# A change to a kernel

A Trainium2 kernel in Tile. Each change is traced through the code before it is run; then its result is given, and at the end why.

## The inputs

From the reference program:

~~~python
D_MODEL = 1024
BATCH = 1
SEQ = 128
DEPTH = 1
DEC_BATCH = 1
DEC_SEQ = 1024
PAST_LEN = 128
GRID_W = 64
POOL_GROUPS = 4
POOL_GROUP_WIDTH = 128
POOL_WIDTH = POOL_GROUPS * POOL_GROUP_WIDTH
POOL_WINDOWS = (2, 4, 8, 16)
LRU_WIDTH = D_MODEL
LRU_HEADS = 16
LRU_HEAD_DIM = LRU_WIDTH // LRU_HEADS
CONV_WIDTH = 4
CONV_LEFT = 2
LRU_C = 8.0
N_EXPERTS = 16
EXPERT_FF = 2048
CAPACITY_FACTOR = 2
N_MOD = 6
IN_WIDTH = POOL_WIDTH + LRU_WIDTH + 2 * D_MODEL
EPS = 1e-6
kernel_name = 'hybrid_pool_rglru_ecmoe_diffusion_step'
_drawn_inputs = setup_inputs
def setup_inputs(seed: int = 0) -> dict:
    key = jax.random.key(seed)
    ks = jax.random.split(key, 32)
    f32 = jnp.float32
    D, P, R, H, Dh, E, F = D_MODEL, POOL_WIDTH, LRU_WIDTH, LRU_HEADS, LRU_HEAD_DIM, N_EXPERTS, EXPERT_FF
    def nrm(k, shape, s):
        return jax.random.normal(k, shape, f32) * s
    a0 = jax.random.uniform(ks[19], (DEPTH, 2, R), f32, 0.9, 0.999)
    return {
        'x_prompt': nrm(ks[0], (BATCH, SEQ, D), 1.0),
        'x_sample': nrm(ks[1], (DEC_BATCH, DEC_SEQ, D), 1.0),
        'state_lru': nrm(ks[2], (DEC_BATCH, DEPTH, 2, R), 0.5),
        'c': nrm(ks[3], (DEC_BATCH, D), 1.0),
        'c_ctx': nrm(ks[4], (D,), 1.0),
        'norm1_g': 1.0 + nrm(ks[5], (DEPTH, D), 0.02),
        'norm2_g': 1.0 + nrm(ks[6], (DEPTH, D), 0.02),
        'final_g': 1.0 + nrm(ks[7], (D,), 0.02),
        'w_mod': nrm(ks[8], (DEPTH, D, N_MOD * D), 0.5 * D ** -0.5),
        'b_mod': nrm(ks[9], (DEPTH, N_MOD * D), 0.02),
        'w_in': nrm(ks[10], (DEPTH, D, IN_WIDTH), D ** -0.5),
        'pool_w': nrm(ks[11], (DEPTH, POOL_GROUPS, POOL_GROUP_WIDTH, POOL_GROUP_WIDTH), POOL_GROUP_WIDTH ** -0.5),
        'pool_scale': 1.0 + nrm(ks[12], (DEPTH, P), 0.02),
        'conv_w': nrm(ks[13], (DEPTH, CONV_WIDTH, R), CONV_WIDTH ** -0.5),
        'conv_b': nrm(ks[14], (DEPTH, R), 0.02),
        'lru_wr': nrm(ks[15], (DEPTH, 2, H, Dh, Dh), Dh ** -0.5),
        'lru_br': nrm(ks[16], (DEPTH, 2, R), 0.02),
        'lru_wi': nrm(ks[17], (DEPTH, 2, H, Dh, Dh), Dh ** -0.5),
        'lru_bi': nrm(ks[18], (DEPTH, 2, R), 0.02),
        'lru_lambda': jnp.log(a0) - jnp.log1p(-a0),
        'w_br_pool': nrm(ks[20], (DEPTH, P, D), P ** -0.5),
        'w_br_lru': nrm(ks[21], (DEPTH, R, D), R ** -0.5),
        'w_out': nrm(ks[22], (DEPTH, D, D), D ** -0.5),
        'router_w': nrm(ks[23], (DEPTH, D, E), D ** -0.5),
        'exp_w1': nrm(ks[24], (DEPTH, E, D, F), D ** -0.5),
        'exp_w3': nrm(ks[25], (DEPTH, E, D, F), D ** -0.5),
        'exp_w2': nrm(ks[26], (DEPTH, E, F, D), F ** -0.5),
    }
def setup_inputs(seed=0):
    import zlib
    import numpy as np
    out = dict(_drawn_inputs(seed))
    spreads = {}
    factors = {'state_lru': 6.698,
     'norm1_g': 3.91,
     'norm2_g': 8.0,
     'final_g': 7.812,
     'pool_scale': 8.0,
     'lru_br': 8.0,
     'lru_bi': 7.358,
     'conv_b': 3.486}
    for name, (base, spread) in spreads.items():
        noise = np.random.default_rng([zlib.crc32(name.encode()), seed]).standard_normal(out[name].shape)
        drawn = base * np.exp(spread * noise) if base else spread * noise
        out[name] = jnp.asarray(drawn.astype(out[name].dtype))
    for name, factor in factors.items():
        out[name] = (out[name] * factor).astype(out[name].dtype)
    return out
~~~

## The kernel

This version passes the check below. Parts that the changes do not touch are left out, as marked.

~~~python
from contextlib import ExitStack
import concourse.bass as bass
import concourse.tile as tile
from concourse import mybir
from concourse._compat import with_exitstack
from concourse.masks import make_identity
F32 = mybir.dt.float32
F32R = mybir.dt.float32r
BF16 = mybir.dt.bfloat16
I32 = mybir.dt.int32
U32 = mybir.dt.uint32
AF = mybir.ActivationFunctionType
OP = mybir.AluOpType
AX = mybir.AxisListType
PSUM = bass.MemoryType.PSUM
DRAM = bass.MemoryType.DRAM
P = 128
D = 1024
KD = D // P
SP = 128
SL = 1024
T = SP + SL
NT = T // P
CH = 384
NCH = T // CH
PW = 512
KP = PW // P
E = 16
FF = 2048
KF = FF // P
CAP = 128
PCAP = 16
S = CAP + PCAP
EPS = 1e-6
LW = 1161
LT = 1158
LL = 130
GW = 64
WINDOWS = (2, 4, 8, 16)
@with_exitstack
def hybrid_step_kernel(ctx: ExitStack, tc: tile.TileContext, x_prompt, x_sample, state_lru, c, c_ctx,
                       norm1_g, norm2_g, final_g, w_mod, b_mod, w_in, pool_w, pool_scale, conv_w, conv_b,
                       lru_wr, lru_br, lru_wi, lru_bi, lru_lambda, w_br_pool, w_br_lru, w_out, router_w,
                       exp_w1, exp_w3, exp_w2, y_prompt, y_sample, new_state):
    nc = tc.nc
    V, A, G, PE, SY = nc.vector, nc.scalar, nc.gpsimd, nc.tensor, nc.sync
    def x_rows(i):
        return x_prompt[0] if i == 0 else x_sample[0, (i - 1) * P:i * P, :]
    const = ctx.enter_context(tc.tile_pool(name="const", bufs=1))
    dram = ctx.enter_context(tc.tile_pool(name="dram", bufs=1, space=DRAM))
    tpp = ctx.enter_context(tc.tile_pool(name="tpp", bufs=2, space=PSUM))
    ctx.enter_context(tc.manual_schedule())
    def tp_tile():
        return tpp.tile([P, 512], F32, name="tp")
    yh_d = dram.tile([KD, P, T], F32R, name="yh_d")
    yl_d = dram.tile([KD, P, T], F32R, name="yl_d")
    m_d = dram.tile([KD, P, T], F32, name="m_d")
    g2_d = dram.tile([KD, P, T], F32, name="g2_d")
    rows_d = dram.tile([8, D], F32, name="rows_d")
# ... lines 60 to 66 stand in the diff
    ini = pst.enter_context(tc.tile_pool(name="ini", bufs=1))
    par_a = ini.tile([P, P], F32, name="par_a")
    par_b = ini.tile([P, P], F32, name="par_b")
    def flat(ap, n):
        return bass.AP(tensor=ap.tensor, offset=ap.offset, ap=[[P, n], [1, P]])
    IA, ofs = {}, 0
    for nm, ap, n in (("c", c, 8), ("ctx", c_ctx, 8), ("n1", norm1_g, 8), ("n2", norm2_g, 8),
                                     ("cw", conv_w, 32), ("cb", conv_b, 8), ("br", lru_br, 16),
                                     ("bi", lru_bi, 16), ("lam", lru_lambda, 16)):
        IA[nm] = ofs
        A.dma_start(par_a[ofs:ofs + n], flat(ap, n))
        ofs += n
    n_a = ofs
    IB, ofs = {}, 0
    for nm, ap, n in (("state", state_lru, 16), ("bm", b_mod, 48), ("ps", pool_scale, 4)):
        IB[nm] = ofs
        A.dma_start(par_b[ofs:ofs + n], flat(ap, n))
        ofs += n
    n_b = ofs
    ident = const.tile([P, P], F32, name="ident")
# ... lines 87 to 114 stand in the diff
    l_a = ini.tile([P, 16], F32, name="l_a")
    l_e = ini.tile([P, 16], F32, name="l_e")
    l_z = ini.tile([P, 16], F32, name="l_z")
    l_q = ini.tile([P, 16], F32, name="l_q")
    def softplus():
        A.activation(l_a, lamc, AF.Abs)
        A.activation(l_e, l_a, AF.Exp, scale=-1.0)
        V.tensor_scalar(l_z, l_e, 2.0, None, op0=OP.add)
        V.reciprocal(l_z, l_z)
        V.tensor_tensor(l_z, l_e, l_z, op=OP.mult)
        V.tensor_tensor(l_q, l_z, l_z, op=OP.mult)
        V.tensor_scalar(l_a, l_q, 1.0 / 17.0, 1.0 / 15.0, op0=OP.mult, op1=OP.add)
        for n in (13, 11, 9, 7, 5, 3, 1):
            V.tensor_tensor(l_a, l_a, l_q, op=OP.mult)
            V.tensor_scalar(l_a, l_a, 1.0 / n, None, op0=OP.add)
        V.tensor_tensor(l_a, l_a, l_z, op=OP.mult)
        V.tensor_scalar(l_e, lamc, -1.0, 0.0, op0=OP.mult, op1=OP.max)
        V.scalar_tensor_tensor(l_a, l_a, 2.0, l_e, op0=OP.mult, op1=OP.add)
        V.tensor_scalar(pk, l_a, 8.0, None, op0=OP.mult)
        V.tensor_scalar(nk, l_a, -8.0, None, op0=OP.mult)
    def rms(ss, tag, n):
        v = const.tile([P, n], F32, name=f"rv_{tag}")
        r = const.tile([P, n], F32, name=f"rr_{tag}")
        q = const.tile([P, n], F32, name=f"rq_{tag}")
        def go(s):
            V.tensor_scalar(v[:, s], ss[:, s], 1.0 / D, EPS, op0=OP.mult, op1=OP.add)
            A.activation(r[:, s], v[:, s], AF.Sqrt)
            V.reciprocal(q[:, s], r[:, s])
            V.tensor_tensor(q[:, s], q[:, s], v[:, s], op=OP.mult)
            V.tensor_tensor(q[:, s], q[:, s], r[:, s], op=OP.add)
            V.tensor_scalar(q[:, s], q[:, s], 0.5, None, op0=OP.mult)
            V.reciprocal(r[:, s], q[:, s])
        return r, go
    modc = const.tile([P, 3, 2, 16], F32, name="modc")
    s1 = const.tile([P, 2, KD], F32, name="s1")
    modcol = const.tile([P, 8, KD], F32, name="modcol")
    st_c = const.tile([P, 2, KD], F32, name="st_c")
    ss1 = const.tile([P, NT], F32, name="ss1")
    ss2 = const.tile([P, NT], F32, name="ss2")
    ss3 = const.tile([P, NT], F32, name="ss3")
    rs1, go1 = rms(ss1, "a", NT)
    rs2, go2 = rms(ss2, "b", NT)
    rs3, go3 = rms(ss3, "c", NT)
    pa = ExitStack()
    acc = pa.enter_context(tc.tile_pool(name="acc", bufs=2, space=PSUM))
    def acc_tile():
        return acc.tile([P, 3, 512], F32, name="a3")
    def split(raw):
        hi = wp.tile([P, 1024], F32R, name="hi")
        lo = wp.tile([P, 1024], F32R, name="lo")
        sh = list(raw.shape[1:])
        h, l = hi, lo
        if len(sh) == 2:
            h = hi[:, :sh[0] * sh[1]].rearrange("p (a b) -> p a b", a=sh[0])
            l = lo[:, :sh[0] * sh[1]].rearrange("p (a b) -> p a b", a=sh[0])
        A.copy(h, raw)
# ... lines 171 to 177 stand in the diff
        PE.matmul(out, wlo, xhi, start=False, stop=last)
    hn_hi = big.tile([P, KD, T], F32R, name="hn_hi", tag="H1")
    hn_lo = big.tile([P, KD, T], F32R, name="hn_lo", tag="H2")
    wm = w_mod[0]
    pmod = ExitStack()
    mrp = pmod.enter_context(tc.tile_pool(name="mrp", bufs=1, side="right"))
    def mod_cols(g, a0, na, mrow):
        t = tp_tile()
        for a in range(na):
            PE.transpose(t[:, 4 * a:4 * a + 4], mrow[:, a * P:(a + 1) * P], ident[:4, :4])
        tv = t[:, :4 * na].rearrange("p (a r) -> p a r", r=4)
        bm = col_b[:, IB["bm"] + g * 16 + a0:IB["bm"] + g * 16 + a0 + na]
        mtmp = mrp.tile([P, na, 2], F32, name="mtmp", bufs=2)
        V.tensor_tensor(mtmp, tv[:, :, 0:2], bm[:, :, None].to_broadcast([P, na, 2]), op=OP.add)
        V.tensor_tensor(modc[:, g, :, a0:a0 + na].rearrange("p z a -> p a z"), tv[:, :, 2:4], mtmp, op=OP.add)
# ... lines 193 to 239 stand in the diff
            dense_chunk(a3, w, kt, xh, xl, ch)
        return a3
    p0 = ExitStack()
    xsp = p0.enter_context(tc.tile_pool(name="xsp", bufs=1))
    xs = xsp.tile([P, NT, D], F32, name="xs")
    junk = xsp.tile([P, D], F32, name="junk")
    wraw = []
    def load_wm(q):
        r = xsp.tile([P, 1024], F32, name="wraw", bufs=7)
        SY.dma_start(r, wm[(q // 2) * P:(q // 2 + 1) * P, (q % 2) * 1024:(q % 2 + 1) * 1024])
        wraw.append(r)
    def load_x(i):
        SY.dma_start(xs[:, i, :], x_rows(i))
# ... lines 253 to 293 stand in the diff
        if n % 2:
            V.tensor_copy(mrow[:, n * 512:(n + 1) * 512], src)
        else:
            A.copy(mrow[:, n * 512:(n + 1) * 512], src)
    mod_cols(0, 0, 16, mrow)
# ... lines 299 to 319 stand in the diff
    spl.pop(("v", 0))
    spl.pop(("v", 1))
    softplus()
# ... lines 323 to 329 stand in the diff
    for a, b in ((0, 2), (LL, LL + 2), (1156, LW)):
        G.memset(vpad[:, a:b], 0.0)
    graw = lp.tile([P, 4, P], F32, name="graw")
    G.memset(graw, 0.0)
    LR = {}
# ... lines 335 to 341 stand in the diff
        A.copy(vpad[:, 132:132 + 256], a3[:, 0, SP:CH])
        A.copy(vpad[:, 388:388 + 768].rearrange("p (a b) -> p a b", a=2), a3[:, 1:3, :CH])
    def conv(j):
        vc = lp.tile([P, LT], F32, name="vc", bufs=2)
        V.tensor_scalar(vc, vpad[:, 2:2 + LT], ca("cw", 16 + j), ca("cb", j), op0=OP.mult, op1=OP.add)
        for k, o in ((0, 0), (1, 1), (3, 3)):
            V.scalar_tensor_tensor(vc, vpad[:, o:o + LT], ca("cw", 8 * k + j), vc, op0=OP.mult, op1=OP.add)
        vhi = lp.tile([P, LT], F32R, name="vhi")
        vlo = lp.tile([P, LT], F32R, name="vlo")
        V.tensor_copy(vhi, vc)
        G.tensor_tensor(vlo, vc, vhi.bitcast(F32), op=OP.subtract)
        ghi = lp.tile([P, 4, P], F32R, name="ghi")
        glo = lp.tile([P, 4, P], F32R, name="glo")
        V.tensor_copy(ghi, graw)
        V.tensor_tensor(glo, graw, ghi.bitcast(F32), op=OP.subtract)
        if j + 1 < KD:
            load_gates(j + 1)
        LR[j] = (vc, vhi, vlo, ghi, glo)
    def gates(j):
        vc, vhi, vlo, ghi, glo = LR[j]
        gt = []
        for m in range(4):
            a3 = acc_tile()
# ... lines 365 to 371 stand in the diff
        tt = []
        for z in range(2):
            t = lp.tile([P, LT], F32, name="lt", bufs=2)
            A.activation(t, gt[z], AF.Tanh, scale=pk[:, 8 * z + j:8 * z + j + 1])
# ... lines 376 to 389 stand in the diff
                o, aa, uu = (t[:, a:b] for t in (tt[z], gt[z], gt[2 + z]))
                if z:
                    o, aa, uu = o[:, ::-1], aa[:, ::-1], uu[:, ::-1]
                V.tensor_tensor_scan(o, aa, uu, init, op0=OP.mult, op1=OP.add)
# ... lines 394 to 400 stand in the diff
            V.tensor_copy(yh[:, o:o + n], tt[0][:, a:b])
            G.tensor_tensor(yl[:, o:o + n], tt[0][:, a:b], yh[:, o:o + n].bitcast(F32), op=OP.subtract)
        G.dma_start(yh_d[j], yh)
        G.dma_start(yl_d[j], yl)
    ppk = ExitStack()
    pdp = ExitStack()
    pyh = ExitStack()
    PADL = 16 * 80
# ... lines 409 to 419 stand in the diff
        pool_sb["icp"] = icp = pp.tile([P, 4, P], F32, name="icp")
        for g, w in enumerate(WINDOWS):
            for t, n in ((icl, GW), (icp, P)):
                G.memset(t[:, g, :], 1.0 / w)
                for q in range(w // 2):
                    G.memset(t[:, g, q:q + 1], 1.0 / (q + w // 2))
                for q in range(n - w // 2 + 1, n):
                    G.memset(t[:, g, q:q + 1], 1.0 / (n - q + w // 2))
        pwr = pp.tile([P, 4, P], F32, name="pwr", tag="ph")
        G.dma_start(pwr, pool_w[0].rearrange("g c d -> c g d"))
        pool_sb["pwh"] = pwh = pp.tile([P, 4, P], F32R, name="pwh")
        pool_sb["pwl"] = pwl = pp.tile([P, 4, P], F32R, name="pwl")
        V.tensor_copy(pwh, pwr)
        V.tensor_tensor(pwl, pwr, pwh.bitcast(F32), op=OP.subtract)
    def pool_evac(g, a3):
        pp, ppad = pool_sb["pool"], pool_sb["pad"]
        lat = ppad[:, :PADL].rearrange("p (r c) -> p r c", c=80)[:, :, 8:8 + GW]
        pro = ppad[:, PADL + 8:PADL + 8 + SP]
        A.copy(pro, a3[:, 0, :SP])
        A.copy(lat[:, 0:4], a3[:, 0, SP:CH].rearrange("p (r c) -> p r c", c=GW))
        for q in range(2):
            A.copy(lat[:, 4 + 6 * q:10 + 6 * q], a3[:, 1 + q, :CH].rearrange("p (r c) -> p r c", c=GW))
        cur, a, b = ppad, 0, PADT
        bufs = [pp.tile([P, PADT], F32, name=f"pw{i}") for i in range(2)]
        for n in range(g + 1):
            nx = bufs[n % 2]
            l, r = (1, 0) if n == 0 else (1 << (n - 1), 1 << (n - 1))
            V.tensor_tensor(nx[:, a + l:b - r], cur[:, a:b - r - l], cur[:, a + l + r:b], op=OP.add)
            cur, a, b = nx, a + l, b - r
        pl = bufs[(g + 1) % 2][:, :T]
        cl = cur[:, :PADL].rearrange("p (r c) -> p r c", c=80)[:, :, 8:8 + GW]
        cp = cur[:, PADL + 8:PADL + 8 + SP]
        pll = pl[:, SP:].rearrange("p (r c) -> p r c", c=GW)
        icb = pool_sb["icl"][:, g, None, :].to_broadcast([P, 16, GW])
        V.tensor_tensor(pll, cl, icb, op=OP.mult)
        V.tensor_tensor(pll, pll, lat, op=OP.subtract)
        V.tensor_tensor(pl[:, :SP], cp, pool_sb["icp"][:, g, :], op=OP.mult)
        V.tensor_tensor(pl[:, :SP], pl[:, :SP], pro, op=OP.subtract)
        ph = pp.tile([P, T], F32R, name="ph", tag="ph")
        plo = pp.tile([P, T], F32R, name="plo")
        V.tensor_copy(ph, pl)
        V.tensor_tensor(plo, pl, ph.bitcast(F32), op=OP.subtract)
        pool_sb[g] = (pl, ph, plo)
    def pool_mm(g):
        pl, ph, plo = pool_sb[g]
        a3 = acc_tile()
        for ch in range(NCH):
            cs = slice(ch * CH, (ch + 1) * CH)
            mm3(a3[:, ch, :CH], pool_sb["pwh"][:, g, :], pool_sb["pwl"][:, g, :], ph[:, cs], plo[:, cs], True, True)
# ... lines 469 to 485 stand in the diff
            V.scalar_tensor_tensor(modcol[:, 2 + z, :], modc[:, 2, z, :8], 1.0, col_a[:, IA["n2"]:IA["n2"] + KD],
                                   op0=OP.add, op1=OP.mult)
            V.tensor_copy(modcol[:, 4 + z, :], modc[:, 1, z, 8:])
            V.tensor_copy(modcol[:, 6 + z, :], modc[:, 2, z, 8:])
        t = tp_tile()
        PE.transpose(t[:64, :P], modcol.rearrange("p a b -> p (a b)"), ident)
        mr = mrp.tile([64, P], F32, name="mr", bufs=1)
        A.copy(mr, t[:64, :P])
        SY.dma_start(rows_d.rearrange("r (j q) -> (r j) q", q=P), mr)
    def gate_evac(a3):
        g = sgp.tile([P, T], F32, name="sg")
        A.activation(g.rearrange("p (a b) -> p a b", a=3), a3[:, :, :CH], AF.Sigmoid)
# ... lines 498 to 508 stand in the diff
            v_evac(va[1])
# ... lines 510 to 522 stand in the diff
                cs = slice(ch * CH, (ch + 1) * CH)
                G.dma_start(y_lo[:, :, cs], yl_d[:, :, cs].rearrange("k p t -> p k t"))
# ... lines 525 to 533 stand in the diff
            a3 = dense(w, KP, pool_sb["yh"], pool_sb["yl"])
        elif kind == "bl":
            a3 = acc_tile()
            hi, lo = w
            for ch in range(NCH):
                cs = slice(ch * CH, (ch + 1) * CH)
                for k in range(KD):
                    PE.matmul(a3[:, ch, :CH], hi[:, k, :], y_hi[:, k, cs], start=k == 0, stop=False)
                    PE.matmul(a3[:, ch, :CH], lo[:, k, :], y_hi[:, k, cs], start=False, stop=False)
            for ch in range(NCH):
                cs = slice(ch * CH, (ch + 1) * CH)
                for k in range(KD):
                    PE.matmul(a3[:, ch, :CH], hi[:, k, :], y_lo[:, k, cs], start=False, stop=k == KD - 1)
        else:
            a3 = dense(w, KD, hn_hi, hn_lo)
        for f in late:
            f()
        late = []
# ... lines 552 to 565 stand in the diff
                y_hi = yhp.tile([P, KD, T], F32R, name="y_hi")
                for k in range(KD):
                    G.dma_start(y_hi[:, k, :], yh_d[k])
        elif kind == "g2":
            A.dma_start(g2_d[j], gate_evac(a3))
            gates(j)
        elif kind == "bp":
            gv = g1s[j].rearrange("p (a b) -> p a b", a=3)
            V.tensor_tensor(gv, gv, a3[:, :, :CH], op=OP.mult)
            G.dma_start(m_d[j], g1s.pop(j))
        else:
            g = sgp.tile([P, T], F32, name="sg")
            m = sgp.tile([P, T], F32, name="sg")
            G.dma_start(g, g2_d[j])
            G.dma_start(m, m_d[j])
            gv = g.rearrange("p (a b) -> p a b", a=3)
            V.tensor_tensor(gv, gv, a3[:, :, :CH], op=OP.mult)
            V.tensor_tensor(g, g, m, op=OP.add)
            A.copy(mg_hi[:, j, :], g)
            V.tensor_tensor(mg_lo[:, j, :], g, mg_hi[:, j, :].bitcast(F32), op=OP.subtract)
    t = tp_tile()
    PE.transpose(t[:16, :P], st_c.rearrange("p a b -> p (a b)"), ident)
    sto = sgp.tile([P, T], F32, name="sg")[:16, :P]
    A.copy(sto, t[:16, :P])
    SY.dma_start(new_state.rearrange("a b z (j q) -> (a b z j) q", q=P), sto)
    pyh.close()
    pa.close()
    wop = pyh.enter_context(tc.tile_pool(name="wop", bufs=1, reuse_waits="tile"))
    pw = ExitStack()
    acc2 = pw.enter_context(tc.tile_pool(name="acc2", bufs=6, space=PSUM))
    wo_hi = wop.tile([P, KD, D], F32R, name="wo_hi")
    wo_lo = big.tile([P, KD, D], F32R, name="wo_lo", tag="H1")
    wos = []
    for k in range(4):
        wos.append(raw_tile())
        SY.dma_start(wos[k], w_out[0, k * P:(k + 1) * P, :])
    for k in range(KD):
        for h in range(2):
            hs = slice(h * 512, (h + 1) * 512)
            A.copy(wo_hi[:, k, hs], wos[k][:, hs])
            (G if k % 4 == 3 else V).tensor_tensor(wo_lo[:, k, hs], wos[k][:, hs], wo_hi[:, k, hs].bitcast(F32),
                                                   op=OP.subtract)
        if k + 4 < KD:
            wos.append(raw_tile())
            SY.dma_start(wos[k + 4], w_out[0, (k + 4) * P:(k + 5) * P, :])
    pmod.close()
    wstk.close()
    route = ctx.enter_context(tc.tile_pool(name="route", bufs=1, side="right"))
    x2p = route.tile([P, D], F32, name="x2p")
    lg = route.tile([P, NT, E], F32, name="lg")
    aff = route.tile([E, T], F32, name="aff")
    ptk = ExitStack()
    tk = ptk.enter_context(tc.tile_pool(name="tk", bufs=2, side="right", reuse_waits="tile"))
# ... lines 619 to 621 left out
    SY.dma_start(rw, router_w[0].rearrange("(k p) e -> p k e", p=P))
    g1r = [tk.tile([P, D], F32, name=f"g1r{z}", bufs=1) for z in range(2)]
    mrows = {}
    def load_mrows(z):
        mrows[z] = (tk.tile([P, D], F32, name="s2r", bufs=1), tk.tile([P, D], F32, name="t2r", bufs=1))
        SY.dma_start(mrows[z][0], row(2 + z))
        SY.dma_start(mrows[z][1], row(4 + z))
    for z in range(2):
        SY.dma_start(g1r[z], row(z))
    load_mrows(0)
    x2s = {}
    def project(i, h):
        z = 1 if i else 0
        hs = slice(h * 512, (h + 1) * 512)
        if h == 0:
            x2s[i] = x2p if i == 0 else sgp.tile([P, T], F32, name="sg")[:, :D]
            SY.dma_start(x2s[i], x_rows(i))
        ps = acc2.tile([P, 512], F32, name="a2")
        ts = slice(i * P, (i + 1) * P)
# ... lines 641 to 643 left out
        V.tensor_tensor(tmp, ps, g1r[z][:, hs], op=OP.mult)
        V.tensor_tensor(x2s[i][:, hs], x2s[i][:, hs], tmp, op=OP.add)
    def mm3_t(out, xhi, xlo, whi, wlo, first, last):
        PE.matmul(out, xhi, whi, start=first, stop=False)
        PE.matmul(out, xlo, whi, start=False, stop=False)
        PE.matmul(out, xhi, wlo, start=False, stop=last)
    hns = {}
    def norm2(i):
# ... lines 652 to 654 left out
        A.activation(hn, x2, AF.Square, accum_out=ss2[:, i:i + 1])
        go2(slice(i, i + 1))
        V.scalar_tensor_tensor(hn, x2, rs2[:, i:i + 1], mrows[z][0], op0=OP.mult, op1=OP.mult)
        V.tensor_tensor(hn, hn, mrows[z][1], op=OP.add)
        if i == 0:
            load_mrows(1)
        else:
            SY.dma_start(x3_d[(i - 1) * P:i * P, :], x2)
        SY.dma_start(hn_d[i * P:(i + 1) * P, :], hn)
        hns[i] = hn
    def router(i):
        hn = hns.pop(i)
        ht = tk.tile([P, KD, P], F32, name="ht", bufs=1)
        for h in range(2):
            t = tp_tile()
            for k in range(4):
                PE.transpose(t[:, k * P:(k + 1) * P], hn[:, (4 * h + k) * P:(4 * h + k + 1) * P], ident)
            A.copy(ht[:, 4 * h:4 * h + 4, :], t.rearrange("p (a b) -> p a b", a=4))
        t = tp_tile()
        for k in range(KD):
            PE.matmul(t[:E, :P], rw[:, k, :], ht[:, k, :], start=k == 0, stop=k == KD - 1)
        lt = tk.tile([E, P], F32, name="lt2")
        A.copy(lt, t[:E, :P])
        t = tp_tile()
        PE.transpose(t[:, :E], lt, ident[:E, :E])
        A.copy(lg[:, i, :], t[:, :E])
    steps = [(0, 0), (1, 0)]
    for i in range(NT):
        steps.append((i, 1))
        if i + 2 < NT:
            steps.append((i + 2, 0))
    done = []
    for i, h in steps:
        project(i, h)
        if h == 1:
            if done:
                router(done.pop())
            norm2(i)
            done.append(i)
    router(done.pop())
    ptk.close()
    pw.close()
    pyh.close()
    pdp.close()
    psg.close()
    p1.close()
    sm = ctx.enter_context(tc.tile_pool(name="sm", bufs=1, side="right"))
    mx = sm.tile([P, NT], F32, name="mx")
    V.tensor_reduce(mx, lg, axis=AX.X, op=OP.max)
    V.tensor_tensor(lg, lg, mx[:, :, None].to_broadcast([P, NT, E]), op=OP.subtract)
    A.activation(lg, lg, AF.Exp)
    V.tensor_reduce(mx, lg, axis=AX.X, op=OP.add)
    V.reciprocal(mx, mx)
    V.tensor_tensor(lg, lg, mx[:, :, None].to_broadcast([P, NT, E]), op=OP.mult)
    for g in range(3):
        t = tp_tile()
        for q in range(3):
            PE.transpose(t[:E, q * P:(q + 1) * P], lg[:, 3 * g + q, :], ident)
        A.copy(aff[:, g * CH:(g + 1) * CH], t[:E, :CH])
# ... lines 714 to 719 left out
    def choose(a, val, idx, n):
        for r in range(n // 8):
            s = slice(8 * r, 8 * r + 8)
# ... lines 723 to 732 left out
    choose(aff[:, :SP], pval, pidx, PCAP)
    V.tensor_copy(pixf, pidx)
    for g in range(2):
        es = slice(8 * g, 8 * g + 8)
        A.dma_start(pgv[:, g:g + 1], pval[es])
        A.dma_start(pgf[:, g:g + 1], pixf[es])
    choose(aff[:, SP:], lval, lidx, CAP)
    V.tensor_copy(lixf, lidx)
    t = tp_tile()
    PE.transpose(t[:, :E], lval, ident[:E, :E])
    PE.transpose(t[:, E:2 * E], lixf, ident[:E, :E])
    V.tensor_copy(lgi, t[:, E:2 * E])
    V.tensor_scalar(lgn, t[:, E:2 * E], float(SP), None, op0=OP.add)
# ... lines 746 to 748 left out
    ep = pe.enter_context(tc.tile_pool(name="ep", bufs=1, reuse_waits="tile"))
    acc3 = pe.enter_context(tc.tile_pool(name="acc3", bufs=3, space=PSUM))
# ... lines 751 to 754 left out
    for e in range(E):
        for fb in range(4):
            for w in (exp_w1, exp_w3):
                for kh in range(2):
                    chunks.append(w[0, e, kh * 512:(kh + 1) * 512, fb * 512:(fb + 1) * 512])
        for db in range(2):
            for q in range(4):
                chunks.append(exp_w2[0, e, q * 512:(q + 1) * 512, db * 512:(db + 1) * 512])
    NC = len(chunks)
    RB, HB = 3, 6
    raw, hl = {}, {}
    def load_chunk(n):
        if n < NC:
            r = ep.tile([P, 4, 512], F32, name="raw", bufs=RB)
            SY.dma_start(r, chunks[n].rearrange("(k p) f -> p k f", p=P))
            raw[n] = r
    def split_chunk(n):
        if n >= NC:
            return
        r = raw.pop(n)
        hi = ep.tile([P, 4, 512], F32R, name="hi", bufs=HB)
        lo = ep.tile([P, 4, 512], BF16, name="lo", bufs=HB)
        A.copy(hi, r)
        V.tensor_tensor(lo[:, :3], r[:, :3], hi[:, :3].bitcast(F32), op=OP.subtract)
        G.tensor_tensor(lo[:, 3], r[:, 3], hi[:, 3].bitcast(F32), op=OP.subtract)
        hl[n] = (hi, lo)
        load_chunk(n + RB)
    def x_fetch(src, idx, tag="xg"):
        xg = ep.tile([P, D], F32, name="xg", tag=tag, bufs=2 if tag == "rows" else 1)
        G.indirect_dma_start(out=xg, out_offset=None, in_=src,
                             in_offset=bass.IndirectOffsetOnAxis(ap=idx, axis=0))
        return xg
    def to_cols(xg, dst):
        for h in range(2):
            t = tp_tile()
            for k in range(4):
                PE.transpose(t[:, k * P:(k + 1) * P], xg[:, (4 * h + k) * P:(4 * h + k + 1) * P], ident)
            A.copy(dst[:, 4 * h:4 * h + 4, :], t.rearrange("p (a b) -> p a b", a=4))
    xps = {}
    def x_cols(e, xg):
# ... lines 795 to 802 left out
        G.tensor_copy(xf[:, :, CAP:], xps[e // 8][:, :, q:q + PCAP])
        x2 = ep.tile([P, KD, 2 * S], F32R, name="x2", bufs=2)
        xb = ep.tile([P, KD, S], BF16, name="xb", bufs=2)
        A.copy(x2[:, :, :S], xf)
        G.tensor_tensor(x2[:, :, S:], xf, x2[:, :, :S].bitcast(F32), op=OP.subtract)
        A.copy(xb, xf)
        return x2, xb
    iot = ep.tile([P, P], F32, name="iot")
    G.iota(iot, pattern=[[1, P]], base=0, channel_multiplier=0, allow_small_or_imprecise_dtypes=True)
    yps = {}
    def products(wt, x2, xb, j, a, q, k0, first, last):
        o = a[:, q, :2 * S]
        js = slice(j * P, (j + 1) * P)
        nw = 4 * len(wt)
        for k in range(nw):
            PE.matmul(o, wt[k // 4][0][:, k % 4, js], x2[:, k0 + k, :], start=first and k == 0, stop=False)
        for k in range(nw):
            PE.matmul(o[:, S:], wt[k // 4][1][:, k % 4, js], xb[:, k0 + k, :], start=False,
                      stop=last and k == nw - 1)
    def sums(a, dst):
        b = ep.tile([P, 2, S], F32, name="bs", bufs=3)
        A.copy(b, a[:, :, S:2 * S])
        V.tensor_tensor(dst, a[:, :, :S], b, op=OP.add)
    def acc_pair():
        return acc3.tile([P, 2, 512], F32, name="ac")
    def finish(e, ot):
        rows = ep.tile([P, D], F32, name="rows", bufs=2)
        for h in range(2):
            t = tp_tile()
            for k in range(4):
                PE.transpose(t[:, k * P:(k + 1) * P], ot[:, 4 * h + k, :CAP], ident)
            V.scalar_tensor_tensor(rows[:, h * 512:(h + 1) * 512], t, lgv[:, e:e + 1], g2r[1][:, h * 512:(h + 1) * 512],
                                   op0=OP.mult, op1=OP.mult)
        G.indirect_dma_start(out=x3_d[:, :], out_offset=bass.IndirectOffsetOnAxis(ap=lgi[:, e:e + 1], axis=0),
                             in_=rows, in_offset=None, compute_op=OP.add)
# ... lines 838 to 916 left out
    A.dma_start(fg, bass.AP(tensor=final_g.tensor, offset=final_g.offset, ap=[[0, P], [1, D]]))
# ... lines 918 to 921 left out
            x3 = ep.tile([P, 4, 512], F32, name="raw", bufs=RB).rearrange("p a b -> p (a b)")[:, :D]
            SY.dma_start(x3, x3_d[(i - 1) * P:i * P, :])
        o = ep.tile([P, D], F32, name="rows", bufs=2)
        A.activation(o, x3, AF.Square, accum_out=ss3[:, i:i + 1])
# ... lines 926 to 933 left out
def kernel(**inputs):
# ... lines 935 to 941 left out
    for name in _INS:
        a = _np.ascontiguousarray(inputs[name])
        arrays[f"in_{name}_dram"] = a
        args.append(nc.dram_tensor(f"in_{name}_dram", a.shape, _mybir.dt.from_np(a.dtype), kind="ExternalInput").ap())
    for i, (shape, dtype) in enumerate(_OUTS):
        dt = _mybir.dt.from_np(_np.dtype(dtype))
        args.append(nc.dram_tensor(f"out_{i}_dram", shape, dt, kind="ExternalOutput").ap())
# ... lines 949 to 952 left out
~~~

## The check

Each version is built for the chip and then run in the instruction-level simulator with its race detector on. The run must end, and the outputs must be finite and agree with the reference within bounds. A version can fail by a data race, a semaphore race, a deadlock, NaN or inf, wrong values, a read of memory that it has not written, or a refusal by the build. The simulator fills memory that was never written with NaN and refuses most reads of bytes that still belong to an earlier tile. Tile gives a tile its slot at its first write; tiles of one tag take their slots in the order in which the code first writes them, while other ready work may be reordered; a deadlock over slots is found when the kernel is built.

## Change 1, to the kernel above

~~~diff
--- before.py
+++ after.py
@@ -60,7 +60,7 @@
     hn_d = dram.tile([T, D], F32, name="hn_d")
     x3_d = dram.tile([SL, D], F32, name="x3_d")
     wstk = ExitStack()
-    wp = wstk.enter_context(tc.tile_pool(name="wp", bufs=3, side="right"))
+    wp = wstk.enter_context(tc.tile_pool(name="wp", bufs=4, side="right"))
     p1 = ExitStack()
     big = p1.enter_context(tc.tile_pool(name="big", bufs=1))
     pst = ExitStack()
@@ -87,28 +87,10 @@
     make_identity(nc, ident)
     col_a = const.tile([P, P], F32, name="col_a")
     col_b = const.tile([P, P], F32, name="col_b")
-    tpa = tp_tile()
-    PE.transpose(tpa[:, :n_a], par_a[:n_a], ident[:n_a, :n_a])
-    A.copy(col_a[:, :n_a], tpa[:, :n_a])
-    tpb = tp_tile()
-    PE.transpose(tpb[:, :n_b], par_b[:n_b], ident[:n_b, :n_b])
-    V.tensor_copy(col_b[:, :n_b], tpb[:, :n_b])
     def ca(nm, j):
         return col_a[:, IA[nm] + j:IA[nm] + j + 1]
     def cb(nm, j):
         return col_b[:, IB[nm] + j:IB[nm] + j + 1]
-    sil = const.tile([P, 2, KD], F32, name="sil")
-    A.activation(sil[:, 0, :], col_a[:, IA["ctx"]:IA["ctx"] + KD], AF.Silu)
-    A.activation(sil[:, 1, :], col_a[:, IA["c"]:IA["c"] + KD], AF.Silu)
-    zer = ini.tile([P, P], F32, name="zer")
-    G.memset(zer, 0.0)
-    cond = const.tile([P, KD, P], F32R, name="cond")
-    for k in range(KD):
-        V.tensor_copy(cond[:, k, :], zer)
-    for z in range(2):
-        V.tensor_copy(cond[:, :, z], sil[:, z, :])
-    for z in range(2):
-        V.tensor_tensor(cond[:, :, 2 + z], sil[:, z, :], cond[:, :, z].bitcast(F32), op=OP.subtract)
     lamc = col_a[:, IA["lam"]:IA["lam"] + 16]
     nk = const.tile([P, 16], F32, name="nk")
     pk = const.tile([P, 16], F32, name="pk")
@@ -171,7 +153,7 @@
         V.tensor_tensor(l, raw, h.bitcast(F32), op=OP.subtract)
         return h, l
     def raw_tile():
-        return wp.tile([P, 1024], F32, name="raw", bufs=4)
+        return wp.tile([P, 1024], F32, name="raw", bufs=3)
     def mm3(out, whi, wlo, xhi, xlo, first, last):
         PE.matmul(out, whi, xhi, start=first, stop=False)
         PE.matmul(out, whi, xlo, start=False, stop=False)
@@ -193,47 +175,49 @@
     seq = []
     for j in range(8):
         seq += [("v", j), ("g2", j)]
-    seq += [("g1", 0)] + [("p", j) for j in range(4)] + [("g1", 1), ("bp", 0), ("bp", 1)]
+    seq += [("g1", 0), ("p", 0), ("p", 1), ("p", 2), ("p", 3), ("g1", 1), ("bp", 0), ("bp", 1)]
     for j in range(2, 8):
         seq += [("g1", j), ("bp", j)]
-    seq += [("bl", j) for j in range(8)]
-    full = []
-    n = 0
-    for jb in seq:
-        if jb[0] != "v" and jb[0] != "g2" and n < 16:
+    full = [("v", 0), ("v", 1), ("g2", 0), ("g2", 1)]
+    for n, jb in enumerate(seq[4:]):
+        full.append(jb)
+        if n < 32:
             full.append(("m", n))
-            n += 1
-        full.append(jb)
-    seq = [("v", 0), ("v", 1), ("g2", 0), ("g2", 1)] + full[4:]
+    seq = full + [("bl", j) for j in range(8)]
     first = {"v": 512, "p": 0, "g1": 1536, "g2": 2560, "bp": 0, "bl": 0}
     need = []
     for i, (kind, j) in enumerate(seq):
         if kind == "m":
-            for h in range(2):
-                need.append((i, wm[h * 512:(h + 1) * 512, 2048 + j * 256:2048 + (j + 1) * 256], 4, 256, h))
+            q, h = divmod(j, 2)
+            need.append((i, wm[h * 512:(h + 1) * 512, 2048 + q * 256:2048 + (q + 1) * 256], 4, 256))
         else:
             w = w_br_pool[0] if kind == "bp" else w_br_lru[0] if kind == "bl" else w_in[0]
             c0 = first[kind] + j * P
-            need.append((i, w[:, c0:c0 + P], KP if kind == "bp" else KD, P, 0))
+            need.append((i, w[:, c0:c0 + P], KP if kind == "bp" else KD, P))
     raws, spl = {}, {}
     issued = [0]
     def issue(n):
         while issued[0] < min(n, len(need)):
-            i, w, kt, nc_, h = need[issued[0]]
+            i, w, kt, nc_ = need[issued[0]]
             v = raw_tile()[:, :kt * nc_].rearrange("p (k f) -> p k f", k=kt)
             SY.dma_start(v, w.rearrange("(k p) f -> p k f", p=P))
-            raws[i, h] = v
+            raws[i] = v
             issued[0] += 1
-    def do_split(i):
-        if seq[i][0] == "m":
-            spl[seq[i]] = [split(raws.pop((i, h))) for h in range(2)]
-        else:
-            spl[seq[i]] = split(raws.pop((i, 0)))
-    def dense_chunk(a3, w, kt, xh, xl, ch):
+    done_split = [0]
+    def do_split(n):
+        while done_split[0] < min(n, len(seq)):
+            i = done_split[0]
+            issue(i + 1)
+            spl[seq[i]] = split(raws.pop(i))
+            done_split[0] += 1
+            issue(i + 3)
+    def dense_chunk(a3, w, kt, xh, xl, ch, hook=None):
         hi, lo = w
         cs = slice(ch * CH, (ch + 1) * CH)
         for k in range(kt):
             mm3(a3[:, ch, :CH], hi[:, k, :], lo[:, k, :], xh[:, k, cs], xl[:, k, cs], k == 0, k == kt - 1)
+            if hook is not None:
+                hook(k)
     def dense(w, kt, xh, xl):
         a3 = acc_tile()
         for ch in range(NCH):
@@ -253,41 +237,70 @@
     for q in range(7):
         load_wm(q)
     mp = [acc_tile(), acc_tile()]
+    wsp = [split(wraw[q]) for q in range(2)]
+    tpa = tp_tile()
+    PE.transpose(tpa[:, :n_a], par_a[:n_a], ident[:n_a, :n_a])
+    A.copy(col_a[:, :n_a], tpa[:, :n_a])
+    tpb = tp_tile()
+    PE.transpose(tpb[:, :n_b], par_b[:n_b], ident[:n_b, :n_b])
+    V.tensor_copy(col_b[:, :n_b], tpb[:, :n_b])
+    sil = const.tile([P, 2, KD], F32, name="sil")
+    A.activation(sil[:, 0, :], col_a[:, IA["ctx"]:IA["ctx"] + KD], AF.Silu)
+    A.activation(sil[:, 1, :], col_a[:, IA["c"]:IA["c"] + KD], AF.Silu)
+    zer = ini.tile([P, P], F32, name="zer")
+    G.memset(zer, 0.0)
+    cond = const.tile([P, KD, P], F32R, name="cond")
+    for k in range(KD):
+        V.tensor_copy(cond[:, k, :], zer)
+    for z in range(2):
+        V.tensor_copy(cond[:, :, z], sil[:, z, :])
+    for z in range(2):
+        V.tensor_tensor(cond[:, :, 2 + z], sil[:, z, :], cond[:, :, z].bitcast(F32), op=OP.subtract)
+    def sq1(g):
+        for i in range(3 * g, 3 * g + 3):
+            A.activation(junk, xs[:, i, :], AF.Square, accum_out=ss1[:, i:i + 1])
+    def norm1(g):
+        go1(slice(3 * g, 3 * g + 3))
+        for i in range(3 * g, 3 * g + 3):
+            V.tensor_scalar(xs[:, i, :], xs[:, i, :], rs1[:, i:i + 1], None, op0=OP.mult)
     for q in range(2 * KD):
         k, h = divmod(q, 2)
-        hi, lo = split(wraw[q])
+        hi, lo = wsp[q] if q < 2 else split(wraw[q])
         if q + 7 < 2 * KD:
             load_wm(q + 7)
+        if q == 1:
+            for i in range(3):
+                load_x(i)
+        if q == 10:
+            sq1(0)
+        if q == 13:
+            norm1(0)
         for n in range(2):
             ch = 2 * h + n
             o = mp[ch // 3][:, ch % 3, :]
             PE.matmul(o, cond[:, k, :], hi[:, n * 512:(n + 1) * 512], start=k == 0, stop=False)
             PE.matmul(o, cond[:, k, :], lo[:, n * 512:(n + 1) * 512], start=False, stop=k == KD - 1)
         if q == 9:
-            for i in range(3):
-                load_x(i)
             issue(2)
             for i in range(3, NT):
                 load_x(i)
-    def norm1(g):
-        gs = slice(3 * g, 3 * g + 3)
-        for i in range(3 * g, 3 * g + 3):
-            A.activation(junk, xs[:, i, :], AF.Square, accum_out=ss1[:, i:i + 1])
-        go1(gs)
-        for i in range(3 * g, 3 * g + 3):
-            V.tensor_scalar(xs[:, i, :], xs[:, i, :], rs1[:, i:i + 1], None, op0=OP.mult)
-    def hn_chunk(ch):
+    def hn_cols(ch, k):
         cs = slice(ch * CH, (ch + 1) * CH)
-        for k in range(KD):
-            t = tp_tile()
-            for q in range(3):
-                PE.transpose(t[:, q * P:(q + 1) * P], xs[:, 3 * ch + q, k * P:(k + 1) * P], ident)
-            f = xsp.tile([P, CH], F32, name="hf", bufs=3)
-            for a, b, z in ([(0, SP, 0), (SP, CH, 1)] if ch == 0 else [(0, CH, 1)]):
-                sc, bi = s1[:, z, k:k + 1], modc[:, 0, z, k:k + 1]
-                A.activation(hn_hi[:, k, ch * CH + a:ch * CH + b], t[:, a:b], AF.Identity, bias=bi, scale=sc)
+        t = tp_tile()
+        for q in range(3):
+            PE.transpose(t[:, q * P:(q + 1) * P], xs[:, 3 * ch + q, k * P:(k + 1) * P], ident)
+        f = xsp.tile([P, CH], F32, name="hf", bufs=2)
+        for a, b, z in ([(0, SP, 0), (SP, CH, 1)] if ch == 0 else [(0, CH, 1)]):
+            sc, bi = s1[:, z, k:k + 1], modc[:, 0, z, k:k + 1]
+            if k % 3:
+                A.activation(f[:, a:b], t[:, a:b], AF.Identity, bias=bi, scale=sc)
+            else:
                 V.tensor_scalar(f[:, a:b], t[:, a:b], sc, bi, op0=OP.mult, op1=OP.add)
-            (G if k % 3 == 2 else V).tensor_tensor(hn_lo[:, k, cs], f, hn_hi[:, k, cs].bitcast(F32), op=OP.subtract)
+        if k % 3:
+            V.tensor_copy(hn_hi[:, k, cs], f)
+        else:
+            A.copy(hn_hi[:, k, cs], f)
+        (G if k % 3 == 2 else V).tensor_tensor(hn_lo[:, k, cs], f, hn_hi[:, k, cs].bitcast(F32), op=OP.subtract)
     mrow = xsp.tile([4, 2048], F32, name="mrow")
     for n in range(4):
         src = mp[n // 3][:4, n % 3, :]
@@ -299,21 +312,26 @@
     for z in range(2):
         V.scalar_tensor_tensor(s1[:, z, :], modc[:, 0, z, 8:], 1.0, col_a[:, IA["n1"]:IA["n1"] + KD],
                                op0=OP.add, op1=OP.mult)
-    norm1(0)
-    do_split(0)
-    do_split(1)
-    hn_chunk(0)
-    norm1(1)
+    do_split(2)
+    for k in range(KD):
+        hn_cols(0, k)
+        if k == 2:
+            sq1(1)
+        if k == 5:
+            norm1(1)
     va = [acc_tile(), acc_tile()]
-    def dense_v(j, ch):
-        dense_chunk(va[j], spl["v", j], KD, hn_hi, hn_lo, ch)
-    dense_v(0, 0)
-    hn_chunk(1)
-    norm1(2)
+    def dense_v(j, ch, hook=None):
+        dense_chunk(va[j], spl["v", j], KD, hn_hi, hn_lo, ch, hook)
+    def hook1(k):
+        hn_cols(1, k)
+        if k == 2:
+            sq1(2)
+        if k == 5:
+            norm1(2)
+    dense_v(0, 0, hook1)
     dense_v(1, 0)
-    dense_v(0, 1)
-    hn_chunk(2)
-    issue(5)
+    dense_v(0, 1, lambda k: hn_cols(2, k))
+    do_split(4)
     dense_v(1, 1)
     dense_v(0, 2)
     dense_v(1, 2)
@@ -323,7 +341,7 @@
     p0.close()
     pst.close()
     psg = ExitStack()
-    sgp = psg.enter_context(tc.tile_pool(name="sgp", bufs=3))
+    sgp = psg.enter_context(tc.tile_pool(name="sgp", bufs=2))
     lw = ExitStack()
     lp = lw.enter_context(tc.tile_pool(name="lp", bufs=1))
     vpad = lp.tile([P, LW], F32, name="vpad")
@@ -335,7 +353,7 @@
     def load_gates(j):
         for m, w in enumerate((lru_wr, lru_wi)):
             for h in range(2):
-                G.dma_start(graw[h * 64:(h + 1) * 64, 2 * m:2 * m + 2, h * 64:(h + 1) * 64],
+                SY.dma_start(graw[h * 64:(h + 1) * 64, 2 * m:2 * m + 2, h * 64:(h + 1) * 64],
                              w[0, :, 2 * j + h].rearrange("z d e -> d z e"))
     def v_evac(a3):
         A.copy(vpad[:, 2:2 + SP], a3[:, 0, :SP])
@@ -365,7 +383,7 @@
             for ch in range(3):
                 cs = slice(ch * 386, (ch + 1) * 386)
                 mm3(a3[:, ch, :386], ghi[:, m, :], glo[:, m, :], vhi[:, cs], vlo[:, cs], True, True)
-            r = lp.tile([P, LT], F32, name="gate", bufs=4)
+            r = lp.tile([P, LT], F32, name="gate", bufs=5)
             A.activation(r.rearrange("p (a b) -> p a b", a=3), a3[:, :, :386], AF.Sigmoid,
                          bias=ca("br" if m < 2 else "bi", 8 * (m % 2) + j))
             gt.append(r)
@@ -376,14 +394,17 @@
             tt.append(t)
         for z in range(2):
             A.activation(gt[z], gt[z], AF.Exp, scale=nk[:, 8 * z + j:8 * z + j + 1])
+            q = lp.tile([P, LT], F32, name="lq", bufs=1)
+            A.activation(q, gt[z], AF.Square)
+            V.scalar_tensor_tensor(tt[z], q, 1.0, tt[z], op0=OP.add, op1=OP.mult)
+        for z in range(2):
             G.tensor_tensor(gt[2 + z], gt[2 + z], vc, op=OP.mult)
-        for z in range(2):
-            q = lp.tile([P, LT], F32, name="lq", bufs=1)
-            G.tensor_tensor(q, gt[z], gt[z], op=OP.mult)
-            V.scalar_tensor_tensor(tt[z], q, 1.0, tt[z], op0=OP.add, op1=OP.mult)
         for z in range(2):
             A.activation(tt[z], tt[z], AF.Sqrt)
             V.tensor_tensor(gt[2 + z], gt[2 + z], tt[z], op=OP.mult)
+        LR[j] = (gt, tt)
+    def scans(j):
+        gt, tt = LR.pop(j)
         for z in range(2):
             for n, (a, b) in enumerate(((0, SP), (LL, LL + SL))):
                 init = 0.0 if n == 0 else cb("state", 8 * z + j)
@@ -394,7 +415,7 @@
         V.tensor_copy(st_c[:, 0, j:j + 1], tt[0][:, SP - 1:SP])
         V.tensor_copy(st_c[:, 1, j:j + 1], tt[1][:, 0:1])
         yh = lp.tile([P, T], F32R, name="yh", tag="lq", bufs=1)
-        yl = lp.tile([P, T], F32R, name="yl", tag="gate", bufs=4)
+        yl = lp.tile([P, T], F32R, name="yl", tag="gate", bufs=5)
         for a, b, o in ((0, SP, 0), (LL, LL + SL, SP)):
             n = b - a
             V.tensor_tensor(tt[0][:, a:b], tt[0][:, a:b], tt[1][:, a:b], op=OP.add)
@@ -409,11 +430,11 @@
     PADT = PADL + 144
     pool_sb = {}
     def pool_setup():
-        dp = pdp.enter_context(tc.tile_pool(name="dp", bufs=1))
+        dp = pdp.enter_context(tc.tile_pool(name="dp", bufs=1, reuse_waits="tile"))
         pool_sb["dp"] = dp
         yp = dp.tile([P, 2, KP, T], F32R, name="yp", tag="D")
         pool_sb["yh"], pool_sb["yl"] = yp[:, 0], yp[:, 1]
-        pp = pool_sb["pool"] = ppk.enter_context(tc.tile_pool(name="pp", bufs=1))
+        pp = pool_sb["pool"] = ppk.enter_context(tc.tile_pool(name="pp", bufs=1, reuse_waits="tile"))
         pool_sb["pad"] = ppad = pp.tile([P, PADT], F32, name="ppad")
         G.memset(ppad, 0.0)
         pool_sb["icl"] = icl = pp.tile([P, 4, GW], F32, name="icl")
@@ -469,17 +490,18 @@
         A.activation(pl.rearrange("p (a b) -> p a b", a=3), a3[:, :, :CH], AF.Copy, scale=cb("ps", g))
         V.tensor_copy(pool_sb["yh"][:, g, :], pl)
         G.tensor_tensor(pool_sb["yl"][:, g, :], pl, pool_sb["yh"][:, g, :].bitcast(F32), op=OP.subtract)
-    def mod_block(q, w):
-        t = tp_tile()
-        for h in range(2):
-            hi, lo = w[h]
-            for k in range(4):
-                kk = 4 * h + k
-                PE.matmul(t[:, :256], cond[:, kk, :], hi[:, k, :], start=kk == 0, stop=False)
-                PE.matmul(t[:, :256], cond[:, kk, :], lo[:, k, :], start=False, stop=kk == KD - 1)
-        mrow = mrp.tile([4, 256], F32, name="mrow", bufs=2)
-        A.copy(mrow, t[:4, :256])
-        return lambda: mod_cols(1 + q // 8, 2 * (q % 8), 2, mrow)
+    mod_ps = {}
+    def mod_block(q, h, w):
+        t = mod_ps.setdefault(q, tp_tile() if h == 0 else None)
+        hi, lo = w
+        for k in range(4):
+            kk = 4 * h + k
+            PE.matmul(t[:, :256], cond[:, kk, :], hi[:, k, :], start=kk == 0, stop=False)
+            PE.matmul(t[:, :256], cond[:, kk, :], lo[:, k, :], start=False, stop=kk == KD - 1)
+        if h:
+            mrow = mrp.tile([4, 256], F32, name="mrow", bufs=2)
+            A.copy(mrow, t[:4, :256])
+            later.append([5, lambda: mod_cols(1 + q // 8, 2 * (q % 8), 2, mrow)])
     def mod_rows():
         for z in range(2):
             V.tensor_copy(modcol[:, z, :], modc[:, 1, z, :8])
@@ -498,11 +520,14 @@
         return g
     g1s = {}
     late = []
+    later = []
     load_gates(0)
     v_evac(va[0])
     for j in range(2):
-        do_split(2 + j)
+        do_split(5 + j)
         conv(j)
+        if j:
+            scans(0)
         a3 = dense(spl.pop(("g2", j)), KD, hn_hi, hn_lo)
         A.dma_start(g2_d[j], gate_evac(a3))
         if j == 0:
@@ -510,13 +535,12 @@
         gates(j)
     for i in range(4, len(seq)):
         kind, j = seq[i]
-        issue(sum(1 for q in need if q[0] <= i))
-        if i == 4:
-            do_split(i)
-        if i + 1 < len(seq):
-            issue(sum(1 for q in need if q[0] <= i + 1))
-            do_split(i + 1)
-        issue(sum(1 for q in need if q[0] <= i + 1) + 3)
+        do_split(i + 4)
+        for d in list(later):
+            d[0] -= 1
+            if d[0] <= 0:
+                d[1]()
+                later.remove(d)
         if kind == "bl" and j == 0:
             y_lo = big.tile([P, KD, T], F32R, name="y_lo", tag="H1")
             for ch in range(NCH):
@@ -525,9 +549,9 @@
             mg_hi = pool_sb["dp"].tile([P, KD, T], F32R, name="mg_hi", tag="D")
             mg_lo = big.tile([P, KD, T], F32R, name="mg_lo", tag="H2")
         if kind == "m":
-            late.append(mod_block(j, spl.pop((kind, j))))
-            if j == 15:
-                late.append(mod_rows)
+            mod_block(j // 2, j % 2, spl.pop((kind, j)))
+            if j == 31:
+                later.append([6, mod_rows])
             continue
         w = spl.pop((kind, j))
         if kind == "bp":
@@ -552,14 +576,16 @@
         if kind == "v":
             v_evac(a3)
             conv(j)
+            scans(j - 1)
         elif kind == "p":
-            if j == 0:
-                lw.close()
-                pool_setup()
             pool_evac(j, a3)
             late.append(lambda j=j: pool_mm(j))
         elif kind == "g1":
             g1s[j] = gate_evac(a3)
+            if j == 0:
+                scans(KD - 1)
+                lw.close()
+                pool_setup()
             if j == 3:
                 ppk.close()
                 yhp = pyh.enter_context(tc.tile_pool(name="yhp", bufs=1, reuse_waits="tile"))
~~~

### Trace

**Step 1. The hunks in order.**
- `wp` bufs 3→4 (tags `hi`, `lo`); `raw_tile` bufs 4→3.
- `tpa`/`tpb`, `sil`, `zer` and `cond` move to just before the modulation loop.
- `seq`: 32 half-blocks `m` instead of 16; `do_split` becomes a running counter, as `issue` already is; `dense_chunk` gains `hook`.
- The modulation loop takes `wsp`, `sq1(0)`, `norm1(0)` and earlier x loads. `hn_chunk` becomes `hn_cols(ch, k)`, with `hf` 3→2.
- `sgp` 3→2. `load_gates` moves from G to SY.
- `gates`: `gate` 4→5, and the square moves to A. `scans(j)` is split off.
- `dp` and `pp` get `reuse_waits="tile"`.
- `mod_block` holds one `tp` bank over two halves; a `later` list with countdowns is added. `lw.close()` moves to `g1` 0.

**Step 2. Moved setup.** Is anything read before it is written? `lamc` is only a view of `col_a`; `softplus()` runs after the loop, and the copy into `col_a` now stands before it. `cond` is filled before the first `PE.matmul(o, cond[:, k, :], ...)`. `IB`/`col_b` are first read in `mod_cols`, later. `wsp` splits wraw 0 and 1 into two of four hi/lo slots, and q=0 and 1 take them from `wsp`. `load_wm(q + 7)` reuses wraw slot q after split q. The names resolve and every byte has a writer.

**Step 3. The weight ring.** `issue(2)` loads raw 0 and 1. `do_split(2)`: i=0 splits, then `issue(3)`; i=1 splits, then `issue(4)`. Raws 2 and 3 are outstanding, within 3 slots. `do_split(4)` splits jobs 2 and 3, so jobs 0 to 3 fill four hi/lo slots. In the prefix, `do_split(5)` splits job 4 over job 0, whose last read is `dense_v(0, 2)`, already written in the code. `do_split(6)` splits job 5 over job 1. At i=4, `do_split(8)` splits 6 and 7 over the g2 jobs 2 and 3, both used. At a middle trip i=30, job 33 replaces job 29, used one trip earlier. At i=75 the `min(n, len(seq))` stops it. No split waits on a later matmul.

**Step 4. Job counts.** The old `seq` has 16+8+12=36 entries; `seq[4:]` gives 32, so m 0..31 all appear and m31 is i=67. `divmod(j, 2)` gives q 0..15 and columns up to 2048+4096=6144, the width of `w_mod`. The half is 4x256=1024 elements, matching `split`.

**Step 5. `mod_block` and PSUM.** Can another `tp` user fall inside the held tile? m0 is i=5 and m1 is i=7. m1's countdown of 5 fires at i=12; m2 and m3 sit at 9 and 11, m4 at 13. So `mod_cols(q)` fires at 12+4q, between q+1's close and q+2's open. `setdefault` at h=1 evaluates None and returns the stored tile. Start is at kk=0 only, and intervening matmuls go to other banks, so its written bits survive, as the Trainium skill's "PSUM — Partial Sum Buffer" requires. `mrow` q lives to 12+4q and q+2 is written at 15+4q: two buffers suffice. m31 at 67 puts the last `mod_cols` at 72 and `mod_rows` (6) at 73, before the loop ends at 75. The lambda captures locals of one call.

**Step 6. Norm and hooks.** x 0..2 load at q=1, square at q=10, scale at q=13. Rows 3..5 are squared at k=2 and scaled at k=5 of chunk 0, before `hn_cols(1, 0)`. Rows 6..8 are scaled at k=5 inside `hook1`, before the hook with chunk 2. `dense_v(0, 1)` reads chunk 1 after `hook1` ended; `dense_v(0, 2)` comes after all chunk-2 hooks. Transposes between matmuls write `tp` banks, not `va`. In `hn_cols`, both branches fill all of `f` before `hn_hi` and `hn_lo` read it; G reads SBUF only.

**Step 7. Scans.** Does `scans` see the right LR? `conv(1)` writes LR[1], `scans(0)` pops the pair left by `gates(0)`, then `gates(1)` follows. At v2: `conv(2)`, `scans(1)`. At g1 0: `scans(7)`, then `lw.close()`. Tags: four `gate` plus `yl` is five; `lq` passes q, q, `yh` in order; `lt` pairs are released before the next `gates`. The square reads `gt[z]` after Exp, and `q` is the same value as before. `vc` j has its last read in `gates(j)`, within two buffers.

**Step 8. `load_gates` on SY.** The load waits for V's `ghi`/`glo` reads, which depend on PE work whose raws stand earlier in SY's order. It cannot circle back. The G memset and the DMA touch the same tile, which Tile orders.

**Step 9. `sgp` at 2.** g1s[0] and g1s[1] fill both slots until bp 0 and 1; nothing else takes `sg` between. `bl` takes g and m. In `project`, x2s[3] first needs a slot at (3, 0), after `norm2(1)`; x2s[2] holds the other. Lines 641 to 643 and 652 to 654 are left out.

**Step 10. `raw` at 3 against `wos`.** Four loads stand before any reader: `for k in range(4): wos.append(raw_tile())`. wos[3] must wait for wos[0]. Its readers are the A copies and V subtractions at k=0, which need the wos[0] load, already ahead on SY, and `wo_hi`/`wo_lo` space, freed by earlier PE work. No SY instruction behind wos[3] feeds them. wos[7] likewise waits for k=4, which needs only wos[4], ahead of it. SY stalls; other engines proceed. There is no cycle, provided the manual schedule lets ready work on other engines pass the blocked load.

**Step 11. Space.** The limit is about 208 KiB ("SBUF — State Buffer" in the Trainium skill). First phase: const 7360, big 73728, ini 1792, xsp 36864+4096+28672+3072+8192=80896, wp 12288+32768=45056, mrp 2816. The sum is 211648, with about 1,200 to spare. LRU phase: 7360+73728+9216+66496+45056+2816=204672. Pool phase: sgp 9216, dp 36864, pp 33472; the sum is 208512. With `yhp`: 7360+73728+9216+36864+36864+47872=211904, where the old version needed 212416. All fit.

**Step 12. Reuse.** `pp` closes at g1 3; `pool_mm(3)` ran as late work in g1 1. `dp` and `pp` are opened after `scans(7)` has written all its `lp` accesses, so per-tile waits have every accessor to refer to.

**Step 13. Weighing.** No certain fault appears. The riskiest new access is the fourth `wos` load into a three-slot tag; `A.copy(wo_hi[:, k, hs], wos[k][:, hs])` and its subtraction at k=0 free the slot without needing that load. If the schedule were strictly global, a slot deadlock would come first. The forecast is a pass.

Verdict before the run: it passes the check (chance of passing: 80 in 100).

### Result

The version passed the check.

## Why change 1 passed

A near version read memory that it had not written, or went out of bounds:

~~~text
RuntimeError: Attempt to read data for sbuf tensor yp_3065 (id: 354) accessed memory that's potentially conflicting with
  - vc_2750 (line 363, id: 321)
~~~

From that version to this one:

~~~diff
--- before.py
+++ after.py
@@ -176,5 +176,5 @@
     for j in range(8):
         seq += [("v", j), ("g2", j)]
-    seq += [("g1", 0), ("p", 0), ("g1", 1), ("p", 1), ("p", 2), ("p", 3), ("bp", 0), ("bp", 1)]
+    seq += [("g1", 0), ("p", 0), ("p", 1), ("p", 2), ("p", 3), ("g1", 1), ("bp", 0), ("bp", 1)]
     for j in range(2, 8):
         seq += [("g1", j), ("bp", j)]
~~~

The version holds because `("g1", 1)` stands between `("p", 3)` and `("bp", 0)` in `seq`. The `p` branch does not fill the pool output itself: it appends `late.append(lambda j=j: pool_mm(j))`. The writes `V.tensor_copy(pool_sb["yh"][:, g, :], pl)` and its `yl` partner belong to `pool_mm`.

The loop runs `for f in late` only after the next job's dense product has been written. An `m` job leaves by `continue` before that point, so the `m` jobs in between do not flush the list.

In this version the dense product of `g1` 1 comes first, then `pool_mm(3)`, and only then does `bp` 0 run `dense(w, KP, pool_sb["yh"], pool_sb["yl"])` over all four groups.

The near version moved `("g1", 1)` to stand after `("p", 0)`. Its `bp` 0 therefore reads group 3 before `pool_mm(3)` is written. Tile makes the read wait only for a write that already stands ahead of it, so the read meets bytes left from the closed `lp` pool. The message names that pair: `yp_3065` read over `vc_2750`. That group 3 is the part read follows from the code, since the message gives no group.

The deciding rule, writer before reader in code order, comes from the code. The refusal of another tile's bytes comes from the check's description and the message.

On a chip. No chip run of this version is shown, and a pass in the simulator leaves that open.

The trace in hindsight. The forecast was right. The deciding place was only touched: step 12 states that `pool_mm(3)` "ran as late work in g1 1", but uses it for the closing of `pp`. No step asks whether `bp` 0 reads group 3 of `yp` after that write, and step 13 ranks the fourth `wos` load as the riskiest access instead.

The job positions and countdowns of steps 3 to 5 and the byte sums of step 11 recount as written.

Step 10 rested on a guess, that a blocked load lets other engines proceed; the pass settles it for the build. Step 9 touched left-out lines in `project` and `norm2`, and the pass shows no fault there.

To carry over. When a job list is reordered and some jobs defer their writes to a list flushed after the next job's product, check that a flushing job stands between the last deferring job and the first reader. Jobs that leave by `continue` do not count.
